# A change to a kernel

A Trainium2 kernel in raw Bass. Each change is traced through the code before it is run; then its result is given, and at the end why.

## The inputs

From the reference program:

~~~python
D_MODEL = 1024
BATCH = 1
SEQ = 256
DEPTH = 2
HEAD_DIM = 64
DIL_PAIRS = ((128, 1), (512, 4), (2048, 16))
N_DIL_GROUPS = len(DIL_PAIRS)
DIL_HEADS_PER_GROUP = 4
DIL_HEADS = N_DIL_GROUPS * DIL_HEADS_PER_GROUP
SB_HEADS = 4
DIL_WIDTH = DIL_HEADS * HEAD_DIM
SB_WIDTH = SB_HEADS * HEAD_DIM
DIL_OUT_WIDTH = DIL_HEADS_PER_GROUP * HEAD_DIM
N_BRANCHES = 2
IN_COLS = 3 * DIL_WIDTH + 3 * SB_WIDTH + N_BRANCHES * D_MODEL
D_FF = 2816
CONV_WIDTH = 3
ROPE_THETA = 500000.0
ROPE_DIM = HEAD_DIM // 4
Q_BLOCK = 128
NORM_EPS = 1e-5
MAX_POS_OFFSET = 4096
MASK_VALUE = -1e30
CHUNK = 64
N_MEM = 256
EPS = 1e-6
NEG_INF = -1e30
H_A = 8
DH_A = 64
D_LAT = 128
H_IDX = 8
DH_IDX = 64
TOPK_MAX = 256
H_B = 4
DH_B = 64
H_C = 16
H_C_KV = 2
G_C = H_C // H_C_KV
DH_C = 64
WINDOW = 128
WIN_CHUNKS = WINDOW // CHUNK
BAND = (WIN_CHUNKS + 1) * CHUNK
H_X = 4
DH_X = 64
D_FF_2 = 4 * D_MODEL
N_BUCKETS = 32
MAX_DIST = 1024
H_BIAS = H_A + H_B + H_C
N_EVEN = (DEPTH + 1) // 2
N_ODD = DEPTH // 2
def setup_inputs(seed=0):
    out = dict(first_inputs(seed))
    for name, value in second_inputs(seed + 1).items():
        if name != "x":
            out[name + "_2"] = value
    return out
def setup_inputs(seed=0):
    import zlib
    import numpy as np
    out = dict(_drawn_inputs(seed))
    spreads = {}
    factors = {'od_sinks_2': 8.0}
    for name, (base, spread) in spreads.items():
        noise = np.random.default_rng([zlib.crc32(name.encode()), seed]).standard_normal(out[name].shape)
        drawn = base * np.exp(spread * noise) if base else spread * noise
        out[name] = __import__('jax').numpy.asarray(drawn.astype(out[name].dtype))
    for name, factor in factors.items():
        out[name] = (out[name] * factor).astype(out[name].dtype)
    return out
~~~

## The kernel

This version passes the check below. Parts that the changes do not touch are left out, as marked.

~~~python
from contextlib import ExitStack
import concourse.bass as bass
import numpy as np
from concourse import mybir
F32 = mybir.dt.float32
F32R = mybir.dt.float32r
BF16 = mybir.dt.bfloat16
I32 = mybir.dt.int32
ALU = mybir.AluOpType
ACT = mybir.ActivationFunctionType
AX = mybir.AxisListType
P = 128
TT = 2
SEQ = TT * P
D = 1024
KD = D // P
DEPTH = 2
HD = 64
DIL = (1, 4, 16)
# ... lines 20 to 27 stand in the diff
FF2 = 4096
MB = 256
NMB = FF2 // MB
EV_COLS = 2760
# ... lines 32 to 67 left out
HALF = CH // 2
HL = 4
# ... lines 70 to 72 left out
BAND_SKEW = 16
# ... lines 74 to 76 left out
def shape_constants():
# ... lines 78 to 96 left out
    for qt in range(TT):
        nk = P * (qt + 1)
        for g in range(NG):
            gap = (qt * P + i)[:, None] - np.arange(nk)[None, :]
            ok = (gap >= 0) & (gap <= DIL_WINDOW[g]) & (gap % DIL[g] == 0)
            at = (0, 3 * P)[qt] + g * nk
            m[:, at:at + nk] = BIG * ~ok
    return c, m
class Plan:
    def __init__(self):
        self.chunks = []
        self.jobs = {}
        self.landed = []
        self.slot_total = [0] * RAW
        self.groups = {}
        self.by_number = []
        self.n_act = self.n_dve = 0
    def job(self, key, pieces):
        ids = []
        for kc, n, srcs in pieces:
            s = len(self.chunks) % RAW
            self.slot_total[s] += 16 * len(srcs)
            ids.append(len(self.chunks))
            self.chunks.append((kc, n, srcs))
            self.landed.append(self.slot_total[s])
        self.jobs[key] = ids
# ... lines 123 to 125 left out
        self.groups[key] = len(self.by_number)
        self.by_number.append((mode, self.n_act, self.n_dve))
def build_network(nc, a, out):
    plan = Plan()
    def rows(w, k0, kc, c0, n):
        return w[k0 * P:(k0 + kc) * P, c0:c0 + n].rearrange("(k p) n -> p k n", p=P)
    def wide(w, c0, n, ks=(0, KD // 2)):
        return [(KD // 2, n, [(0, n, rows(w, k, KD // 2, c0, n))]) for k in ks]
    def tall(w, r0, k):
        return [(2, D, [(0, D, rows(w, r0 // P + j, 2, 0, D))]) for j in range(0, k, 2)]
    plan.group("gains", "act")
    for l in range(DEPTH):
# ... lines 138 to 140 left out
        if l == 0:
            plan.group("conv", "act")
            plan.group("bias", "act")
# ... lines 144 to 150 stand in the diff
            plan.group(("y1", l, g), "split" if g == "b" else "dve")
        plan.job(("pb", l), tall(a["w_proj_b"][l], 0, 2))
        plan.job(("pa", l), tall(a["w_proj_a"][l], 0, 2))
        for g in range(4):
            plan.group(("mix", l, g), "split")
        for j in range(2):
            plan.job(("out1", l, j), wide(a["w_out"][l], 512 * j, 512))
        for g in range(4):
            plan.group(("xf", l, g), "split")
        def up(b):
            w = a["w_up"][l]
            plan.job(("up", l, b), [(KD, FB, [(0, FB, rows(w, 0, KD, c0 + b * FB, FB))]) for c0 in (0, FF1)])
# ... lines 163 to 198 left out
        for tt in range(TT):
            plan.group(("ox", l, tt), "split")
        plan.job(("wo", l), tall(a["xa_wo_2"][l], 0, 2))
        for tt in range(TT):
# ... lines 203 to 224 left out
    GAINS_AT = 8 * (FF1 // P)
# ... lines 226 to 231 left out
    with ExitStack() as ctx:
        def sb(name, shape, dt=F32):
            return ctx.enter_context(nc.sbuf_tensor(name, shape, dt))
        def sem(name):
            return ctx.enter_context(nc.semaphore(name))
        cst = sb("cst", [P, C_COLS])
        raw = sb("raw", [P, RAW, CH])
        whi = sb("whi", [P, HL, HALF], F32R)
        wlo = sb("wlo", [P, HL, HALF], F32R)
        x = sb("x", [P, TT, D])
        act2 = sb("act2", [P, KD, 2, SEQ], F32R)
        ahi, alo = act2[:, :, 0, :], act2[:, :, 1, :]
        mhi = sb("mhi", [P, KD, SEQ], F32R)
        mlo = sb("mlo", [P, KD, SEQ], F32R)
# ... lines 246 to 263 left out
        ps = ctx.enter_context(nc.psum_tensor("ps", [P, 8, 512], F32))
# ... lines 265 to 268 left out
        gates = region[:, 0:4096].rearrange("p (t n) -> p t n", t=TT)
# ... lines 270 to 326 left out
        lo_done = sem("lo_done")
        pe_out = sem("pe_out")
        pe_grp = sem("pe_grp")
        grp_act = sem("grp_act")
# ... lines 331 to 337 left out
        mean_ready = sem("mean_ready")
        chain = sem("chain")
        act_chain = sem("act_chain")
# ... lines 341 to 346 stand in the diff
        q0_ready = sem("q0_ready")
        q1_ready = sem("q1_ready")
        wo_out = sem("wo_out")
# ... lines 350 to 360 left out
        attended_hi = sem("attended_hi")
        attended_lo = sem("attended_lo")
# ... lines 363 to 417 left out
        def dilated_units():
            us = []
            for qt in range(TT):
                nk = P * (qt + 1)
                for h in range(HG):
# ... lines 423 to 428 left out
                    at = (0, 3 * P)[qt]
# ... lines 430 to 512 left out
        for key in [k for l in range(DEPTH) for k in (("mix", l), ("ffn", l))] + [("final", 0)] + \
# ... lines 514 to 518 left out
        by_columns = [k for l in range(DEPTH) for k in (("pa", l), ("down", l, NFB - 1))]
        by_columns += [("w2", l, NMB - 1) for l in range(DEPTH)]
        def wait_product(eng, key, tt, c=1):
            if c == 0 and key in by_columns:
                eng.wait_ge(cols_out, TT * by_columns.index(key) + tt + 1)
            else:
                eng.wait_ge(pe_out, 4 * plan.jobs[key][-1] + 3 + tt)
        def wait_cross_out(eng, l, tt, c):
            if tt == c == 1:
# ... lines 528 to 535 stand in the diff
            return ps[:, b0:b0 + 2, 0:SEQ], ps[:, b0:b0 + 2, SEQ:512]
        def two(t):
            return t.rearrange("p (f n) -> p f n", f=2)
        def row_at(key, l):
# ... lines 540 to 560 left out
        attended, spread, shares = o_nat[:, 0, 0:512], o_nat[:, 1, 0:512], o_nat[:, 0, 512:1024]
# ... lines 562 to 569 left out
        def step_of(first, u, d):
            at = first + (768 * (u % 2) if d["wide"] else SEQ * (u % 4))
# ... lines 572 to 580 left out
        def turned(u, d):
            if d["wide"]:
                return ps[:, 4:6, :].rearrange("p b n -> p (b n)")[:, 0:d["w"]]
            at = d["w"] * (u % 2)
# ... lines 585 to 589 left out
        def values_of(u, d, pair=False):
            if d["wide"]:
                at = 3072 + 768 * (u % 2)
                return work[:, at:at + d["w"]]
            at = 3072 + 512 * (u // 2 % 3)
            if pair:
                return work[:, at:at + pair_width(d)]
            at += d["w"] * (u % 2)
            return work[:, at:at + d["w"]]
        def bank_of(key):
            if key[0] == "qk2" and key[2] in (2, 3):
                return {2: 7, 3: 3}[key[2]]
            if key[0] == "qkx" and key[2] == 2:
# ... lines 603 to 608 stand in the diff
                return (6, 2)[key[2] - 2]
            if key[0] == "xm":
                return (4, 5, 2, 3)[key[3]]
            return 4 + plan.groups[key] % 2
        def group_ready(eng, key):
            eng.wait_ge(pe_grp, plan.groups[key] + 1)
        @block.sync
        def _(sp):
            sp.dma_start(ident, a["cst"][:, C_ID:C_ID + P]).then_inc(ident_in, 16)
            x_src = a["x"][0].rearrange("(t p) d -> p t d", p=P)
            first = plan.chunks[0][2][0][2]
            kh, h = KD // 4, HALF
            sp.dma_start(raw[:, 0, 0:512], first[:, 0, :]).then_inc(first_block_in, 16)
            sp.dma_start(x[:, :, 256:512], x_src[:, :, 256:512]).then_inc(x_mid_in, 16)
            sp.dma_start(raw[:, 0, 512:h], first[:, 1, :]).then_inc(first_half_in, 16)
            sp.dma_start(raw[:, 0, h:CH].rearrange("p (k n) -> p k n", k=kh), first[:, kh:2 * kh, :]).then_inc(landed[0], 16)
# ... lines 625 to 628 left out
            for n in range(2, NCH):
# ... lines 630 to 641 left out
                if n >= RAW:
                    sp.wait_ge(hi_done, 2 * (n - RAW + 1))
                    sp.wait_ge(lo_done, 2 * (n - RAW + 1))
# ... lines 645 to 656 left out
        def _(pool):
# ... lines 658 to 675 left out
            def band_load(h0, n, i):
                at = BAND_SKEW * i
                src = bass.AP(band_dram.tensor, h0 * line + P - 1 - at, [[PITCH, BAND_SKEW], [line, n], [1, SEQ]])
                pool.dma_start(band[at:at + BAND_SKEW, 0:n, :], src).then_inc(band_in, 16)
# ... lines 680 to 683 left out
            for l in range(DEPTH):
                root(("x1", l), 2)
                if l == 0:
                    pool.dma_start(dil_mask, a["masks"]).then_inc(mask_in, 16)
                    pool.dma_start(gate_bias, a["b_gate"][0].partition_broadcast(P)).then_inc(bgate_in, 16)
                    pool.wait_ge(grp_act, plan.by_number[plan.groups["bias"]][1])
# ... lines 690 to 693 left out
                    pool.wait_ge(gate_pre, 2 * NGC)
# ... lines 695 to 698 left out
                if l == DEPTH - 1:
                    pool.wait_ge(pe_grp, plan.groups["mix", l, 3] + 1)
# ... lines 701 to 768 left out
        def _(pe):
            def half_chunk(n, h, hi, lo, k0, outs, first, final, stream=None, at=(0, 0), middle=None):
                kc, cols, _ = plan.chunks[n]
                kh, m = kc // 2, 2 * n + h
                if stream:
                    place = stream["place"]((k0 + (h + 1) * kh - 1) // 2)
                    stream["need"](place)
                pe.wait_ge(lo_done, m + 1)
                wh = whi[:, m % HL, 0:kh * cols].rearrange("p (k n) -> p k n", k=kh)
                wl = wlo[:, m % HL, 0:kh * cols].rearrange("p (k n) -> p k n", k=kh)
                for tt in range(TT):
                    rows_ = slice(tt * P, tt * P + P)
                    for k in range(kh):
                        kx = k0 + h * kh + k
                        for c0, w, bank in outs[tt]:
                            o = ps[:, bank, at[tt]:at[tt] + w]
                            nc.tensor.matmul(o, hi[:, kx, rows_], wh[:, k, c0:c0 + w], start=first and h == 0 and k == 0 and (tt == 0 or at[1] == 0),
                                             stop=False)
                        for c0, w, bank in outs[tt]:
                            o = ps[:, bank, at[tt]:at[tt] + w]
                            nc.tensor.matmul(o, hi[:, kx, rows_], wl[:, k, c0:c0 + w], start=False, stop=False)
                        for c0, w, bank in outs[tt]:
                            o = ps[:, bank, at[tt]:at[tt] + w]
                            mm = nc.tensor.matmul(o, lo[:, kx, rows_], wh[:, k, c0:c0 + w], start=False,
                                                  stop=final and h == 1 and k == kh - 1 and (tt == 1 or at[1] == 0))
                    mm.then_inc(pe_out, 1)
                    if middle and tt == 0:
                        middle()
                if stream:
                    stream["turn_to"](place + stream["ahead"])
            def turned_half(n, h, bank0, stream=None):
# ... lines 800 to 803 left out
                pe.wait_ge(lo_done, m + 1)
                kh, cols = KD // 2, 2 * P
                wh = whi[:, m % HL, :].rearrange("p (k n) -> p k n", k=kh)
                wl = wlo[:, m % HL, :].rearrange("p (k n) -> p k n", k=kh)
                step = 2 if stream else kh
                for k0 in range(0, kh, step):
                    if stream and k0:
                        stream["need"](place(2 * h + 1))
                    for f in range(2):
# ... lines 813 to 817 left out
                        for k in range(k0, k0 + step):
                            kx = kh * h + k
                            mm = nc.tensor.matmul(top, wl[:, k, w], act2[:, kx, 0], start=False, stop=kx == KD - 1)
                        if k0 + step == kh:
                            mm.then_inc(pe_out, 1)
# ... lines 823 to 825 left out
            def spread_row(key, l):
                pe.wait_ge(rstd_ready, rs_count[key, l])
                for tt in range(TT):
                    i = NORM[key, l]
                    mm = nc.tensor.transpose(ps[:, 0, tt * P:tt * P + P], rstd[:, i, tt:tt + 1].to_broadcast([P, P]), ident)
                mm.then_inc(row_out, 1)
            def wide_job(key, hi, lo, banks, n=512, stream=None, before={}, ks=(0, KD // 2), middles={}, skip=0):
                ids = plan.jobs[key]
                for j, i in enumerate(ids):
                    for h in range(2):
                        if 2 * j + h < skip:
                            continue
                        if 2 * j + h in before:
# ... lines 839 to 845 stand in the diff
                        if c == 0:
                            pe.wait_ge(lo_done, m + 1)
                        wh, wl = (w[:, m % HL, 512 * c:512 * c + 512] for w in (whi, wlo))
                        for tt in range(TT):
                            xh, xl = (t[:, k0 + h, tt * P:tt * P + P] for t in (hi, lo))
                            o = ps[:, bank(tt, c), :]
                            nc.tensor.matmul(o, xh, wh, start=first and h == 0, stop=False)
                            nc.tensor.matmul(o, xh, wl, start=False, stop=False)
                            mm = nc.tensor.matmul(o, xl, wh, start=False, stop=h == 1)
                            if c == 1:
# ... lines 856 to 861 stand in the diff
                for tt in range(TT):
                    for c in range(2):
                        o = ps[:, bank(tt, c), :]
                        for h in range(2):
                            m = 2 * n + h
                            if tt == c == 0:
                                pe.wait_ge(lo_done, m + 1)
                            wh, wl = (w[:, m % HL, 512 * c:512 * c + 512] for w in (whi, wlo))
                            xh, xl = (t[:, k0 + h, tt * P:tt * P + P] for t in (hi, lo))
                            nc.tensor.matmul(o, xh, wh, start=False, stop=False)
                            nc.tensor.matmul(o, xh, wl, start=False, stop=False)
                            mm = nc.tensor.matmul(o, xl, wh, start=False, stop=h == 1)
                            if c == 1:
                                if h == 1:
# ... lines 876 to 889 stand in the diff
                        half_chunk(i, h, hi, lo, k0 + 2 * j, outs, first and j == 0, final and j == len(ids) - 1, stream)
                        if between and 2 * j + h == len(ids) - 1:
                            between()
            def group_bank(key):
                back = 4 if key[0] == "xm" else 2
                t = plan.groups[key]
# ... lines 896 to 902 left out
            def turn_blocks(key, srcs):
                bank = group_bank(key)
                for j, src in enumerate(srcs):
                    mm = nc.tensor.transpose(bank[:, j * P:j * P + P], src, ident)
                mm.then_inc(pe_grp, 1)
# ... lines 908 to 910 left out
            def stream(tag, l, src, ready, gs=(0, 1, 2, 3), spares=(0, 0, 0), ahead=2):
                turned, waited = [0], [0]
                def turn_to(i):
# ... lines 914 to 922 left out
                def need(i):
                    while waited[0] <= i:
                        turn_to(waited[0] + ahead - 1)
                        if waited[0] == 0 and spares[1]:
                            spare(spares[1], spares[2])
                        pe.wait_ge(grp_dve, plan.by_number[plan.groups[tag, l, gs[waited[0]]]][2])
# ... lines 929 to 932 left out
            def attention_steps(key):
# ... lines 934 to 949 left out
                def turn(i):
# ... lines 951 to 955 left out
                    for b in range(d["w"] // P):
                        at = b * P
                        mm = nc.tensor.transpose(turned(u, d)[:, at:at + P], step_of(1536, u, d)[:, at:at + P], ident)
                    mm.then_inc(at_x, 1)
                def turn_joint(i):
# ... lines 961 to 964 left out
                    for b in range(d["w"] // P):
                        at = b * P
                        mm = nc.tensor.transpose(turned(u, d)[:, at:at + P], step_of(1536, u, d)[:, at:at + P], ident)
                    mm.then_inc(at_x, 2)
                def values(i):
# ... lines 970 to 975 left out
                    mm.then_inc(at_o, 2 if d["joint"] else 1)
                def column_values(i):
# ... lines 978 to 986 left out
                    mm.then_inc(at_o, 2)
# ... lines 988 to 998 left out
            def attention(key, each=None):
                us = units_of[key]
                wide_units = us[-1]["w"] > SEQ
                scores, turn, values = attention_steps(key)
                n = len(us)
                if wide_units:
                    for i in range(n + WIDE_LAG + 1):
                        if i < n and i % 2 == 0:
                            scores(i)
                        j = i - WIDE_LAG - 2
                        if j >= 0 and j % 2 == 0:
                            values(j)
                        if WIDE_LAG <= i < n + WIDE_LAG - 1:
                            turn(i - WIDE_LAG)
                        if each:
                            each(i)
                    return
                for i in range(0, n + 2 * PAIR_LAG + 2, 2):
                    if i < n:
                        scores(i)
                    if 2 * PAIR_LAG <= i < n + 2 * PAIR_LAG:
                        turn(i - 2 * PAIR_LAG)
                    if 2 * PAIR_LAG + 2 <= i:
                        values(i - 2 * PAIR_LAG - 2)
                    if each:
                        each(i)
                        each(i + 1)
            def memory_stream(l):
                return stream("mem", l, o_nat, lambda h: pe.wait_ge(mem_in, 16 * (l + 1)))
# ... lines 1028 to 1035 left out
            for k in range(KD):
                mm = nc.tensor.transpose(bank[:, 2 * k:2 * k + 2], first_rows[:, k * P:k * P + P], ident[0:2, 0:2])
            mm.then_inc(pe_grp, 1)
            def turn_conv(part):
# ... lines 1040 to 1049 left out
                for k in range(KD):
                    mm = nc.tensor.transpose(bank[:, GAINS_AT + k * n:GAINS_AT + (k + 1) * n], gain_rows[:, k * P:k * P + P], ident[0:n, 0:n])
                mm.then_inc(pe_grp, 1)
# ... lines 1053 to 1055 left out
            sx = stream("x1", 0, x, lambda h: pe.wait_ge((x_in, x_rest_in)[h], 16))
            def first_half():
                def block(hi, w, k, start=False):
                    for tt in range(TT):
                        mm = nc.tensor.matmul(ps[:, yb(tt, 0), :], hi[:, k, tt * P:tt * P + P], w[:, 0, 512 * k:512 * k + 512], start=start, stop=False)
                        if w is wlo and k == 1:
                            mm.then_inc(pe_out, 1)
# ... lines 1063 to 1072 left out
                block(ahi, wlo, 0)
                pe.wait_ge(x_mid_in, 16)
                sx["turn_to"](1)
                pe.wait_ge(grp_dve, nd)
                block(alo, whi, 0)
                pe.wait_ge(hi_done, 1)
                block(ahi, whi, 1)
                block(alo, whi, 1)
                pe.wait_ge(lo_done, 1)
                block(ahi, wlo, 1)
            for l in range(DEPTH):
                def turn_qk(g):
# ... lines 1085 to 1095 stand in the diff
                    if l == 0 and j == 0:
                        first_half()
                    between = {h + 1: lambda h=h: turn_conv(h) for h in range(3)} if l == 0 and j == 1 else {}
                    wide_job(("in1", l, j), ahi, alo, [yb(0, j), yb(1, j)], stream=sx if j == 0 else None, before=between, skip=int(l == 0 and j == 0))
# ... lines 1100 to 1109 left out
                pe.wait_ge(grp_act, plan.by_number[plan.groups["qk1", l, 7]][1])
                pe.wait_ge(grp_dve, plan.by_number[plan.groups["qk1", l, 6]][2])
# ... lines 1112 to 1118 left out
                for h in range(HG):
                    pe.wait_ge(sb_keep, HG * l + h + 1)
                    keep = sbk(h)
                    c = ps[:, h, 0:384]
                    nc.tensor.matmul(c[:, 0:P], tri, keep[:, 0:P], start=True, stop=True)
                    nc.tensor.matmul(c[:, P:SEQ], tri, keep[:, P:SEQ], start=True, stop=False)
# ... lines 1125 to 1130 stand in the diff
                    def head_out(i, q0, q1):
                        return bank[i * HD:(i + 1) * HD, SEQ * (h // 2) + q0:SEQ * (h // 2) + q1]
                    def value(i, s):
# ... lines 1134 to 1136 left out
                    for i in range(2):
                        mm = nc.tensor.matmul(head_out(i, P, SEQ), value(i, 1), sba(h + i)[:, SEQ:384], start=False, stop=True)
                mm.then_inc(pe_grp, 1)
                for f in (6, 7):
                    gate_half(f)
                def turn_shares():
                    bank = group_bank(("y1", l, "a"))
                    pe.wait_ge(spread_ready, l + 1)
                    wait_copied(pe, first_unit["dil", l] + len(units_of["dil", l]) - 1)
                    for b in range(2):
                        for qt in range(TT):
# ... lines 1148 to 1154 stand in the diff
                        h = (i - n) // 2
                        if h == 0:
                            pe.wait_ge(at_t, first_unit["dil", l] + n)
                        half_chunk(plan.jobs["pb", l][0], h, mhi, mlo, 2, [[(0, 512, yb(tt, 0)), (512, 512, yb(tt, 1))] for tt in range(TT)], True, True,
                                   middle=(lambda: turn_head(n - 1)) if h == 0 else None)
# ... lines 1160 to 1172 stand in the diff
                         middles={1: lambda: sm["turn_to"](2)}, before={2: lambda: sm["turn_to"](3)})
                wide_job(("out1", l, 1), mhi, mlo, [yb(0, 1), yb(1, 1)], before={2: lambda: sf["turn_to"](1)})
                def up(b, stream=None):
# ... lines 1176 to 1178 left out
                    turned_chunk(na, 6, stream)
# ... lines 1180 to 1182 left out
                def down(b):
                    pe.wait_ge(ulo, NFB * l + b + 1)
                    tall_job(("down", l, b), mhi, mlo, 2 * (b % 4), lambda tt, c: yb(tt, c), b == 0, b == NFB - 1,
                             inside=(lambda: sx["turn_to"](1)) if l + 1 < DEPTH else None)
# ... lines 1187 to 1192 left out
                if l == DEPTH - 1:
                    pe.wait_ge(b_sum, NFB * DEPTH)
                    sm = memory_stream(0)
# ... lines 1196 to 1202 left out
            for l in range(DEPTH):
# ... lines 1204 to 1212 left out
                def taken(*k):
                    pe.wait_ge(grp_act, plan.by_number[plan.groups[(k[0], l) + k[1:]]][1])
                def even_group(k):
# ... lines 1216 to 1234 left out
                    elif k[0] == "idx":
# ... lines 1236 to 1239 left out
                        for i in range(2):
                            h = 4 * (g // 2) + g % 2 + 2 * i
                            b = half(h)
                            mm = nc.tensor.matmul(bank[:, i * SEQ:i * SEQ + nk], qiT[b:b + 64, h // 2, qt * P:qt * P + P],
                                                  kicT[b:b + 64, 0, 0:nk], start=True, stop=True)
                        mm.then_inc(pe_grp, 1)
                    elif k[0] == "ka":
# ... lines 1247 to 1249 left out
                        for b in range(2):
                            mm = nc.tensor.matmul(bank[:, b * SEQ:(b + 1) * SEQ], ukT[:, 2 * k[1] + b, :], kicT[:, 1, :], start=True, stop=True)
                        mm.then_inc(pe_grp, 1)
# ... lines 1253 to 1280 left out
                if even:
# ... lines 1282 to 1299 left out
                    so = stream("o2", l, o_nat, lambda h: pe.wait_ge(o_ready, o_counts["dsa", l]) if h else pe.wait_ge(diff_ready, TT * (l // 2 + 1)),
                                O2_GROUPS[0])
                    attention(("even", l), even_waits)
# ... lines 1303 to 1449 left out
        def _(act):
# ... lines 1451 to 1456 left out
            def split_half(m_last):
                while n_split[0] <= min(m_last, 2 * NCH - 1):
                    m = n_split[0]
                    n, h = divmod(m, 2)
                    kc, cols, _ = plan.chunks[n]
                    w = kc // 2 * cols
                    if m == 0:
                        act.wait_ge(first_half_in, 16)
                        nc.scalar.copy(whi[:, 0, 512:w], raw[:, 0, 512:w]).then_inc(hi_done, 1)
                        n_split[0] += 1
                        continue
                    elif m == 2:
                        act.wait_ge(second_half_in, 16)
                    elif h == 0 or m in (1, 3):
                        act.wait_ge(landed[n % RAW], plan.landed[n])
                    if m >= HL:
                        act.wait_ge(pe_out, 2 * (m - HL + 1))
                    nc.scalar.copy(whi[:, m % HL, 0:w], raw[:, n % RAW, h * w:h * w + w]).then_inc(hi_done, 1)
                    n_split[0] += 1
            def split_to(n):
                split_half(2 * n + 1)
            def product(key, tt, c=1):
                wait_product(act, key, tt, c)
# ... lines 1480 to 1484 left out
            def stream_hi(tag, l, hi, row=None, gs=range(4), col=None):
                for g in gs:
# ... lines 1487 to 1489 left out
                    if col is not None:
                        nc.scalar.activation(hi[:, 2 * g:2 * g + 2, :], two(bank), ACT.Copy, scale=col).then_inc(grp_act, 1)
                    elif row is None:
                        nc.scalar.copy(hi[:, 2 * g:2 * g + 2, :], two(bank)).then_inc(grp_act, 1)
# ... lines 1494 to 1501 left out
            def blocks(t, b0, n=2):
                return t[:, b0:b0 + n, :].rearrange("p b n -> p (b n)")
            def attention(key, each=None):
                us, u0 = units_of[key], first_unit[key]
                n, wide_units = len(us), us[-1]["wide"]
                slots = 2 if wide_units else 4
                def exponents(i):
                    u, d = u0 + i, us[i]
                    act.wait_ge(at_t, u + 1)
                    if u >= slots:
                        act.wait_ge(at_x, u - slots + 1)
                    s = d["slot"]
                    nc.scalar.activation(step_of(1536, u, d), step_of(0, u, d), ACT.Exp, scale=-1.0,
                                         bias=low[:, d["qt"], s:s + 1], accum_out=den[:, d["qt"], s:s + 1]).then_inc(at_e, 1)
                if wide_units:
                    for i in range(n + WIDE_LAG):
                        if each:
                            each(i)
                        if i < n:
                            exponents(i)
                        j = i - WIDE_LAG
                        if j >= 0 and copied_by[u0 + j][0] == "act":
                            act.wait_ge(at_x, u0 + j + 1)
                            if u0 + j - j % 2:
                                act.wait_ge(at_o, u0 + j - j % 2)
                            nc.scalar.copy(values_of(u0 + j, us[j]), turned(u0 + j, us[j])).then_inc(at_ya, 1)
                    return
                for i in range(0, n + 2 * PAIR_LAG, 2):
                    if each:
                        each(i)
                        each(i + 1)
                    j = i - 2 * PAIR_LAG
                    if j >= 0 and copied_by[u0 + j][0] == "act":
                        act.wait_ge(at_x, u0 + j + 2)
                        act.wait_ge(at_o, u0 + j - 4)
                        nc.scalar.copy(values_of(u0 + j, us[j], True), turned_pair(u0 + j, us[j])).then_inc(at_ya, 1)
                    if i < n:
                        exponents(i)
                        exponents(i + 1)
            def spread_row(key, l):
                act.wait_ge(row_out, row_at(key, l))
                nc.scalar.copy(rstd_row, ps[:, 0, 0:SEQ]).then_inc(row_ready, 1)
# ... lines 1544 to 1559 left out
            nc.scalar.copy(ident_b[:], ident).then_inc(ident_b_ready, 1)
            group_ready(act, "gains")
            nc.scalar.copy(gains[:, :, 0:2], ps[:, bank_of("gains"), 0:2 * KD].rearrange("p (k r) -> p k r", k=KD)).then_inc(grp_act, 1)
            act.wait_ge(grp_act, plan.by_number[plan.groups["gains"]][1])
            def take_conv():
# ... lines 1565 to 1570 left out
                nc.scalar.activation(band_rows, ps[0:NBIAS, 4 + plan.groups["bias"] % 2, :], ACT.Copy, scale=-1.0).then_inc(grp_act, 1)
            for l in range(DEPTH):
                m0 = 2 * plan.jobs["in1", l, 0][0]
                if l == 0:
                    act.wait_ge(first_block_in, 16)
                    nc.scalar.copy(whi[:, 0, 0:512], raw[:, 0, 0:512]).then_inc(first_hi, 1)
# ... lines 1577 to 1582 left out
                f0 = 2 * plan.jobs["gate", l, 0][0]
# ... lines 1584 to 1594 left out
                split_half(f0 + 5)
# ... lines 1596 to 1600 left out
                split_half(f0 + 6)
                for h in range(HG):
                    act.wait_ge(sb_arg, HG * l + h + 1)
                    nc.scalar.activation(sba(h), sba(h), ACT.Exp).then_inc(sb_att, 1)
# ... lines 1605 to 1620 stand in the diff
                stream_hi("xf", l, ahi, row=gain_row["xf", l], gs=(0, 1))
                split_half(n0 + 7)
                stream_hi("xf", l, ahi, row=gain_row["xf", l], gs=(2, 3))
                def low_a(b):
# ... lines 1625 to 1629 left out
                    nc.scalar.copy(two(low_part), halves_of(6)[1]).then_inc(a_low, 1)
                def low_b(b):
# ... lines 1632 to 1635 left out
                    nc.scalar.copy(two(low_part), halves_of(4)[1]).then_inc(b_low, 1)
                for b in range(NFB):
# ... lines 1638 to 1652 left out
                    nc.scalar.copy(blocks(mhi, 2 * (b % 4)), ut).then_inc(uhi, 1)
                n0 = 2 * plan.jobs["down", l, NFB - 1][-1]
                if l == DEPTH - 1:
                    memory_hi(0, n0)
                    act.wait_ge(x_ready, x_count("ffn", l))
                    nc.scalar.activation(junk2[:, D:], x[:, 1, :], ACT.Square, scale=D ** -0.5, accum_out=ss[:, NORM["final",], 1:2]).then_inc(ss_ready, 1)
# ... lines 1659 to 1858 left out
        def _(dve):
# ... lines 1860 to 1870 left out
            def split_half(m_last):
                while n_split[0] <= min(m_last, 2 * NCH - 1):
                    m = n_split[0]
                    n, h = divmod(m, 2)
                    kc, cols, _ = plan.chunks[n]
                    w = kc // 2 * cols
                    dve.wait_ge(hi_done, m + 1)
                    if m == 0:
                        nc.vector.tensor_tensor(wlo[:, 0, 512:w], raw[:, 0, 512:w], whi[:, 0, 512:w].bitcast(F32), ALU.subtract).then_inc(lo_done, 1)
                        n_split[0] += 1
                        continue
                    nc.vector.tensor_tensor(wlo[:, m % HL, 0:w], raw[:, n % RAW, h * w:h * w + w],
                                            whi[:, m % HL, 0:w].bitcast(F32), ALU.subtract).then_inc(lo_done, 1)
                    n_split[0] += 1
            def split_to(n):
                split_half(2 * n + 1)
            def product(key, tt, c=1):
                wait_product(dve, key, tt, c)
# ... lines 1889 to 1909 left out
            def blocks(t, b0, n=2):
                return t[:, b0:b0 + n, :].rearrange("p b n -> p (b n)")
# ... lines 1912 to 2027 left out
            for l in range(DEPTH):
                m0 = 2 * plan.jobs["in1", l, 0][0]
                if l == 0:
                    dve.wait_ge(first_hi, 1)
                    nc.vector.tensor_tensor(wlo[:, 0, 0:512], raw[:, 0, 0:512], whi[:, 0, 0:512].bitcast(F32), ALU.subtract).then_inc(first_lo, 1)
                for g in range(4):
                    if l == 0 or g >= 2:
                        stream_lo("x1", l, ahi, alo, row=gain_row["x1", l], gs=(g,))
# ... lines 2036 to 2041 left out
                def take_qk(g):
                    key = ("qk1", l, g)
                    group_ready(dve, key)
                    if g in (0, 2, 6):
# ... lines 2046 to 2056 stand in the diff
                for j in range(QKV1 // 512):
                    split_half(2 * plan.jobs["in1", l, j][-1] + 5)
                    if j == 2:
                        if l == 0:
                            dve.wait_ge(grp_act, plan.by_number[plan.groups["conv"]][1])
# ... lines 2062 to 2070 left out
                        nc.vector.tensor_tensor(x1, rt[:, 0], rt[:, 1], ALU.subtract)
                        nc.vector.tensor_tensor(x2, rt[:, 2], rt[:, 3], ALU.add).then_inc(rope_done, 1)
                    if j >= 3:
                        take_qk(2 * j - 6)
                take_qk(6)
# ... lines 2076 to 2116 stand in the diff
                nc.vector.tensor_copy(shares, group_bank(key)).then_inc(grp_dve, 1)
                dve.wait_ge(grp_dve, plan.by_number[plan.groups[key]][2])
                dve.wait_ge(at_o, first_unit["dil", l] + len(units_of["dil", l]))
                nc.vector.tensor_tensor(attended, ps[:, 6, :], shares, ALU.mult).then_inc(o_ready, 2)
                def gate_b(c, tt):
                    product(("pb", l), tt)
                    gt = gates[:, tt, D + 512 * c:D + 512 * c + 512]
                    return mark(nc.vector.tensor_tensor(gt, ps[:, yb(tt, c), :], gt, ALU.mult))
                def gate_a(c, n):
                    for tt in range(TT):
                        product(("pa", l), tt, c)
                        o = o_nat[:, tt, 512 * c:512 * c + 512]
                        n = mark(nc.vector.tensor_tensor(o, ps[:, 4 + 2 * c + tt, :], gates[:, tt, 512 * c:512 * c + 512], ALU.mult))
                    after(n)
                    for tt in range(TT):
                        o = o_nat[:, tt, 512 * c:512 * c + 512]
                        nc.vector.tensor_tensor(o, o, gates[:, tt, D + 512 * c:D + 512 * c + 512], ALU.add).then_inc(mixed, 1)
                dve.wait_ge(attended_hi, l + 1)
                nc.vector.tensor_tensor(blocks(mlo, 0), attended, blocks(mhi, 0).bitcast(F32), ALU.subtract).then_inc(attended_lo, 1)
# ... lines 2136 to 2150 stand in the diff
                        product(("out1", l, j), tt)
                        xs = x[:, tt, 512 * j:512 * j + 512]
                        ins = nc.vector.tensor_tensor(xs, xs, ps[:, yb(tt, j), :], ALU.add)
# ... lines 2154 to 2158 left out
                stream_lo("xf", l, ahi, alo, row=gain_row["xf", l], gs=(0, 1))
# ... lines 2160 to 2200 left out
                def low_up(b):
# ... lines 2202 to 2204 left out
                    nc.vector.tensor_tensor(blocks(mlo, 2 * (b % 4)), ut, blocks(mhi, 2 * (b % 4)).bitcast(F32), ALU.subtract).then_inc(ulo, 1)
# ... lines 2206 to 2247 left out
                        nc.vector.scalar_tensor_tensor(out=x[:, tt, cs], in0=x[:, tt, cs], scalar=rstd[:, NORM["final",], tt:tt + 1],
                                                       in1=gain_b[:, cs], op0=ALU.mult, op1=ALU.mult).then_inc(x_ready, 1)
# ... lines 2250 to 2655 left out
~~~

## The check

Each version is built for the chip and then run in the instruction-level simulator with its race detector on. The run must end, and the outputs must be finite and agree with the reference within bounds. A version can fail by a data race, a semaphore race, a deadlock, NaN or inf, wrong values, a read of memory that it has not written, or a refusal by the build. The simulator fills memory that was never written with NaN and refuses most reads of bytes that still belong to an earlier tile.

## Change 1, to the kernel above

~~~diff
--- before.py
+++ after.py
@@ -20,8 +20,9 @@
 DIL_WINDOW = (128, 512, 2048)
 NG, HG = 3, 4
 QKV1 = 3072
-GC = 256
+GC = 512
 NGC = 2 * D // GC
+GATE_HALVES = 4 * NGC
 FF1 = 2816
 FB = 256
 NFB = FF1 // FB
@@ -144,7 +145,7 @@
         for j in range(QKV1 // 512):
             plan.job(("in1", l, j), wide(w, 512 * j, 512))
         for i in range(NGC):
-            plan.job(("gate", l, i), [(KD, GC, [(0, GC, rows(w, 0, KD, QKV1 + GC * i, GC))])])
+            plan.job(("gate", l, i), wide(w, QKV1 + GC * i, GC))
         for g in range(8):
             plan.group(("qk1", l, g), "act" if g % 2 else "dve")
         for g in ("b", "a"):
@@ -341,6 +342,7 @@
         rope_done = sem("rope_done")
         trig_arg = sem("trig_arg")
         trig_done = sem("trig_done")
+        gate_tile = sem("gate_tile")
         gate_pre = sem("gate_pre")
         gate_done = sem("gate_done")
         q_out = sem("q_out")
@@ -528,8 +530,12 @@
                 eng.wait_ge(pe_out, 4 * plan.jobs["wo", l][0] + 4)
             else:
                 eng.wait_ge(wo_out, 3 * l + 2 * tt + c + 1)
-        def gate_bank(l, c):
-            return 9 - plan.groups["y1", l, "b"] % 2 - 4 if c in (1, 3) else 7
+        def gate_bank(c, tt):
+            return ((7, 6), (5, 4), (7, 5), (7, 7))[c][tt]
+        def gates_taken(l, c, tt):
+            return TT * (NGC * l + c) + tt + 1
+        def heads_split(i, last):
+            return {4: 15, 5: 15, 6: 15, 7: last}.get(i, 10 + i)
         def wait_turned(eng, n, f=1):
             eng.wait_ge(pe_out, 4 * n + 3 + f)
         def halves_of(b0):
@@ -603,6 +609,8 @@
                 return 5
             if key[0] == "ox":
                 return key[2]
+            if key[0] == "y1" and key[2] == "b":
+                return 6
             if key[0] == "o2" and key[1] % 2 and key[2] < 2:
                 return (6, 2)[key[2]]
             if key[0] == "o2" and key[1] % 2 == 0 and key[2] >= 2:
@@ -839,7 +847,7 @@
                             before[2 * j + h]()
                         half_chunk(i, h, hi, lo, ks[j], [[(0, n, banks[tt])] for tt in range(TT)], j == 0, j == len(ids) - 1, stream,
                                    middle=middles.get(2 * j + h))
-            def column_chunk(n, hi, lo, k0, bank, first, inside=None):
+            def column_chunk(n, hi, lo, k0, bank, first, inside=None, last=None):
                 for c in range(2):
                     for h in range(2):
                         m = 2 * n + h
@@ -856,6 +864,8 @@
                                 mm.then_inc(pe_out, 1)
                             elif h == 1:
                                 mm.then_inc(cols_out, 1)
+                            if last and c == h == 1 and tt == 0:
+                                last()
                         if inside and c == 1 and h == 0:
                             inside()
             def tile_chunk(n, hi, lo, k0, bank):
@@ -876,14 +886,14 @@
                                     mm.then_inc(pe_out, 3 - 2 * tt)
                             elif h == 1:
                                 mm.then_inc(cols_out, 1)
-            def tall_job(key, hi, lo, k0, bank, first, final, between=None, stream=None, inside=None):
+            def tall_job(key, hi, lo, k0, bank, first, final, between=None, stream=None, inside=None, last=None):
                 ids = plan.jobs[key]
                 for j, i in enumerate(ids):
                     if key == ("w2", DEPTH - 1, NMB - 1) and i == ids[-1]:
                         tile_chunk(i, hi, lo, k0 + 2 * j, bank)
                         continue
                     if key in by_columns and i == ids[-1]:
-                        column_chunk(i, hi, lo, k0 + 2 * j, bank, first and j == 0, inside)
+                        column_chunk(i, hi, lo, k0 + 2 * j, bank, first and j == 0, inside, last)
                         continue
                     outs = [[(0, 512, bank(tt, 0)), (512, 512, bank(tt, 1))] for tt in range(TT)]
                     for h in range(2):
@@ -1085,11 +1095,34 @@
                     c0 = 2 * P * g if g < 6 else 2304 + 2 * P * (g - 6)
                     turn_blocks(("qk1", l, g), [proj[:, tt, c0 + b * P:c0 + (b + 1) * P] for b in range(2) for tt in range(TT)])
                 def gate_half(f):
-                    c, h = divmod(f, 2)
-                    if h == 0 and c:
-                        pe.wait_ge(gate_pre, 2 * (NGC * l + (c if c > 4 else c - 1)))
-                    bank = gate_bank(l, c)
-                    half_chunk(plan.jobs["gate", l, c][0], h, ahi, alo, 0, [[(0, GC, bank)], [(0, GC, bank)]], True, True, None, (0, GC))
+                    c, q = divmod(f, 4)
+                    if c == NGC - 1:
+                        gate_tiles(q)
+                        return
+                    if f == 8:
+                        pe.wait_ge(gate_pre, gates_taken(l, 1, 0))
+                    j, h = divmod(q, 2)
+                    half_chunk(plan.jobs["gate", l, c][j], h, ahi, alo, j * (KD // 2), [[(0, GC, gate_bank(c, tt))] for tt in range(TT)], j == 0, j == 1)
+                def gate_tiles(f):
+                    c = NGC - 1
+                    tt, part = divmod(f, 2)
+                    bank = gate_bank(c, tt)
+                    if part == 0:
+                        pe.wait_ge(gate_pre, gates_taken(l, c, 0) if tt else gates_taken(l, c - 1, 0))
+                    for q in (2 * part, 2 * part + 1):
+                        m = 2 * plan.jobs["gate", l, c][0] + q
+                        if tt == 0:
+                            pe.wait_ge(lo_done, m + 1)
+                        wh, wl = (w[:, m % HL, :].rearrange("p (k n) -> p k n", k=2) for w in (whi, wlo))
+                        for k in range(2):
+                            xh, xl = (t[:, 2 * q + k, tt * P:tt * P + P] for t in (ahi, alo))
+                            nc.tensor.matmul(ps[:, bank, :], xh, wh[:, k, :], start=q == k == 0, stop=False)
+                            nc.tensor.matmul(ps[:, bank, :], xh, wl[:, k, :], start=False, stop=False)
+                            mm = nc.tensor.matmul(ps[:, bank, :], xl, wh[:, k, :], start=False, stop=q == 3 and k == 1)
+                        if tt:
+                            mm.then_inc(pe_out, 2)
+                        elif q == 3:
+                            mm.then_inc(gate_tile, 1)
                 for j in range(QKV1 // 512):
                     if j >= 2:
                         pe.wait_ge(ev_act, evs_act(l, j - 2))
@@ -1125,6 +1158,7 @@
                     nc.tensor.matmul(c[:, P:SEQ], ones, keep[:, SEQ:384], start=False, stop=True)
                     nc.tensor.matmul(c[:, SEQ:384], tri, keep[:, SEQ:384], start=True, stop=True).then_inc(sb_sum, 1)
                 gate_half(5)
+                pe.wait_ge(gate_pre, gates_taken(l, 0, 1))
                 bank = group_bank(("y1", l, "b"))
                 for h in range(0, HG, 2):
                     pe.wait_ge(sb_att, HG * l + h + 2)
@@ -1148,7 +1182,7 @@
                             mm = nc.tensor.transpose(bank[:, SEQ * b + P * qt:SEQ * b + P * qt + P], spread[:, SEQ * qt + P * b:SEQ * qt + P * b + P], ident)
                     mm.then_inc(pe_grp, 1)
                 def between_heads(i):
-                    if 8 + i < 2 * NGC:
+                    if 8 + i < GATE_HALVES:
                         gate_half(8 + i)
                     n = len(units_of["dil", l])
                     if i in (n, n + 2):
@@ -1160,13 +1194,17 @@
                         if h == 0:
                             turn_shares()
                     if i == 1:
+                        pe.wait_ge(gate_pre, gates_taken(l, 1, 1))
+                    if i == 3:
                         pe.wait_ge(grp_dve, plan.by_number[plan.groups["y1", l, "b"]][2])
+                    if i == 5:
+                        pe.wait_ge(gate_pre, gates_taken(l, 2, 1))
                 _, turn_head, _ = attention_steps(("dil", l))
                 attention(("dil", l), between_heads)
                 pe.wait_ge(attended_lo, l + 1)
                 pe.wait_ge(gate_pre, 2 * NGC * (l + 1))
-                tall_job(("pa", l), mhi, mlo, 0, lambda tt, c: 4 + 2 * c + tt, True, True)
                 sm = stream("mix", l, o_nat, lambda h: pe.wait_ge(mixed, 4 * l + 2 * h + 2), ahead=1)
+                tall_job(("pa", l), mhi, mlo, 0, lambda tt, c: 4 + 2 * c + tt, True, True, last=lambda: sm["turn_to"](0))
                 sm["turn_to"](1)
                 sf = stream("xf", l, x, x_half(x_count("mix", l)))
                 wide_job(("out1", l, 0), mhi, mlo, [yb(0, 0), yb(1, 0)], stream=sm,
@@ -1605,16 +1643,16 @@
                 split_half(f0 + 10)
                 take(("y1", l, "b"), blocks(mhi, 2))
                 split_half(f0 + 11)
-                attention(("dil", l), each=lambda i: split_half(f0 + 10 + i))
+                attention(("dil", l), each=lambda i: split_half(f0 + heads_split(i, 16)))
                 act.wait_ge(gate_pre, 2 * NGC * (l + 1))
                 for c0 in (D, 0):
                     nc.scalar.activation(gates[:, :, c0:c0 + D], gates[:, :, c0:c0 + D], ACT.Sigmoid).then_inc(gate_done, 1)
                 act.wait_ge(o_ready, o_counts["dil", l])
                 nc.scalar.copy(blocks(mhi, 0), attended).then_inc(attended_hi, 1)
-                split_half(f0 + 2 * NGC + 4)
-                split_half(f0 + 2 * NGC + 5)
+                split_half(f0 + GATE_HALVES + 4)
                 stream_hi("mix", l, mhi, gs=(0, 1))
-                split_half(f0 + 2 * NGC + 7)
+                split_half(f0 + GATE_HALVES + 5)
+                split_half(f0 + GATE_HALVES + 7)
                 stream_hi("mix", l, mhi, gs=(2, 3))
                 n0 = 2 * plan.jobs["out1", l, 1][0]
                 split_half(n0 + 3)
@@ -2046,11 +2084,14 @@
                         nc.vector.tensor_scalar(blocks(qT, 2 * g), group_bank(key), -SCALE, None, ALU.mult).then_inc(grp_dve, 1)
                     else:
                         nc.vector.tensor_copy(blocks(qT, 2 * g), group_bank(key)).then_inc(grp_dve, 1)
-                def gate_out(c):
+                def gate_out(c, tiles=range(TT)):
                     at = slice(GC * c, GC * (c + 1))
-                    for tt in range(TT):
-                        dve.wait_ge(pe_out, 4 * plan.jobs["gate", l, c][0] + 4)
-                        nc.vector.scalar_tensor_tensor(out=gates[:, tt, at], in0=ps[:, gate_bank(l, c), GC * tt:GC * (tt + 1)],
+                    for tt in tiles:
+                        if c == NGC - 1 and tt == 0:
+                            dve.wait_ge(gate_tile, l + 1)
+                        else:
+                            product(("gate", l, c), tt)
+                        nc.vector.scalar_tensor_tensor(out=gates[:, tt, at], in0=ps[:, gate_bank(c, tt), :],
                                                        scalar=rstd[:, NORM["x1", l], tt:tt + 1], in1=gate_bias[:, at],
                                                        op0=ALU.mult, op1=ALU.add).then_inc(gate_pre, 1)
                 f0 = 2 * plan.jobs["gate", l, 0][0]
@@ -2076,41 +2117,42 @@
                 split_half(f0 + 4)
                 dve.wait_ge(bgate_in, 16 * (l + 1))
                 dve.wait_ge(rstd_ready, rs_count["x1", l])
-                gate_out(0)
                 for h in range(HG):
                     dve.wait_ge(sb_z, HG * l + h + 1)
                     n = mark(nc.vector.tensor_tensor(sbz(h), ps[:, h, 0:384], cst[:, C_SBM:C_SBM + 384], ALU.add))
                     after(n)
                     nc.vector.scalar_tensor_tensor(out=sba(h), in0=sbz(h), scalar=-1.0, in1=sbz(h), op0=ALU.mult, op1=ALU.max).then_inc(sb_abs, 1)
                 split_half(f0 + 5)
-                gate_out(1)
                 for h in range(HG):
                     dve.wait_ge(sb_ln, HG * l + h + 1)
                     nc.vector.scalar_tensor_tensor(out=sbk(h), in0=sbz(h), scalar=0.0, in1=sba(h), op0=ALU.min,
                                                    op1=ALU.subtract).then_inc(sb_keep, 1)
                 split_half(f0 + 6)
+                gate_out(0)
                 for h in range(HG):
                     dve.wait_ge(sb_sum, HG * l + h + 1)
                     nc.vector.tensor_tensor(sba(h), ps[:, h, 0:384], sbz(h), ALU.subtract).then_inc(sb_arg, 1)
-                split_half(f0 + 7)
-                gate_out(2)
                 split_half(f0 + 10)
                 lo_of(("y1", l, "b"), mhi, mlo, 2)
-                gate_out(3)
+                gate_out(1)
                 split_half(f0 + 11)
                 if l == 0:
                     dve.wait_ge(mask_in, 16)
                 def between(i, after=False):
                     n = len(units_of["dil", l])
                     if i == n and not after:
+                        split_half(f0 + 16)
                         dve.wait_ge(at_e, first_unit["dil", l] + n)
                         nc.vector.reciprocal(rden[:, :, 0:HG], den[:, :, 0:HG]).then_inc(share_ready, 1)
-                        gate_out(3 + i // 2)
+                        split_half(f0 + 17)
+                        gate_out(3, (1,))
                     if after != (i >= n):
                         return
-                    if 0 < i < n and i % 2 == 0:
-                        gate_out(3 + i // 2)
-                    split_half(f0 + 10 + i)
+                    if i == 4:
+                        gate_out(2)
+                    if i == 6:
+                        gate_out(3, (0,))
+                    split_half(f0 + heads_split(i, 15))
                 attention(("dil", l), between, lambda i: between(i, True))
                 key = ("y1", l, "a")
                 group_ready(dve, key)
@@ -2136,15 +2178,15 @@
                 dve.wait_ge(gate_done, 2 * l + 1)
                 gate_b(0, 0)
                 n = gate_b(0, 1)
-                split_half(f0 + 2 * NGC + 4)
-                gate_b(1, 0)
+                split_half(f0 + GATE_HALVES + 4)
                 dve.wait_ge(gate_done, 2 * l + 2)
                 gate_a(0, n)
-                split_half(f0 + 2 * NGC + 5)
+                gate_b(1, 0)
                 stream_lo("mix", l, mhi, mlo, gs=(0, 1))
+                split_half(f0 + GATE_HALVES + 5)
                 n = gate_b(1, 1)
                 gate_a(1, n)
-                split_half(f0 + 2 * NGC + 7)
+                split_half(f0 + GATE_HALVES + 7)
                 stream_lo("mix", l, mhi, mlo, gs=(2, 3))
                 def add_out(j):
                     for tt in range(TT):
~~~

### Trace

1. The hunks, in order.
 - GC goes 256→512, so NGC = 2048/512 = 4 and GATE_HALVES = 16.
 - Each gate job becomes two chunks of KD//2 = 4 k-blocks by 512 columns.
 - A semaphore `gate_tile` is added. `gate_bank(c, tt)` returns c0 (7,6), c1 (5,4), c2 (7,5), c3 (7,7). `gates_taken` and `heads_split` are new.
 - Group ("y1", l, "b") is pinned to bank 6.
 - `column_chunk` and `tall_job` get `last`.
 - PE: `gate_half` is rewritten and `gate_tiles` is new, with added waits on `gate_pre` before the y1 b group and in `between_heads`. The mix stream is created before "pa".
 - ACT: the split schedule moves.
 - DVE: `gate_out` moves and takes tiles; the splits and gate_b order move.

2. Chunk counts. Before, 8 gate jobs of one chunk (8 k-blocks × 256 = 2048 columns) gave 8 chunks and 16 halves. After, 4 jobs of 2 chunks (4 × 512 = 2048) give 8 chunks and 16 halves. The raw slot and whi half (1024) sizes are the same. The pool's `gate_pre` wait `2 * NGC` becomes 8; `gate_out` increments TT × 4 = 8 per layer. The later `2 * NGC * (l + 1)` waits agree. The order of increments is c0t0, c0t1, c1t0, c1t1, c2t0, c2t1, c3t0, c3t1, so `gates_taken(l,c,tt)` = 2(4l+c)+tt+1 is right.

3. PE order of halves. f = 0..5 are issued before y1 b (0 to 4 partly in left-out lines, 5 shown), then 6 and 7, then 8+i in heads. c0 is f 0..3, c1 4..7, c2 8..11 and c3 12..15. Half order 0..15 matches ring order m. Each `half_chunk` increments `pe_out` twice, once per tt.

4. `gate_tiles` counts. f=12 (q=0) gives tt 0 part 0, halves 0,1; f=13 gives tt 0 part 1, halves 2,3; f=14 gives tt 1 part 0; f=15 gives tt 1 part 1. For tt=1 each half gives `pe_out` += 2, total 8 over four halves, equal to 4 halves × 2. For tt=0, `gate_tile` += 1 once per layer at q==3, matching `dve.wait_ge(gate_tile, l + 1)`. The four halves 12..15 occupy exactly HL = 4 slots until tt=1 is done. ACT for m = f0+16 needs `pe_out` ≥ 2(f0+13), reached after tt=1 half 0. The wait at tt==0 covers tt 1.

5. `product(("gate", l, c), tt)` waits for 4·last_chunk + 3 + tt. The last chunk n has halves 2n and 2n+1; before them `pe_out` is 4n. Half 2n gives 4n+2, then half 2n+1 tt=0 gives 4n+3 and tt=1 gives 4n+4. Correct for c 0..2. For c3, tt=1 the last increment takes 4n+2 to 4n+4, so 4n+4 is met only at the end. Correct.

6. Does ACT/DVE supply halves in time? At f=12 (i=4) and f=13 (i=5), PE wants halves 12..15 early. ACT: before attention it splits to f0+11, then `heads_split(i)` gives i=0:10, 1:11, 2:12, 3:13, 4:15, 5:15, 6:15, 7:16. With units: HG=4 heads, TT=2, so n=8 units; one qt is wide (3·256=768) and one is 384. The units end in `us[-1]["w"] > SEQ`, so the wide path applies. ACT calls `each(i)` before `exponents(i)`. For i=4 ACT splits 14 and 15, needing `pe_out` ≥ 2(12), i.e. halves through 11. PE issues half 11 in `each(3)` and half 10 in `each(2)`.

7. Does PE reach `each(3)` without `exponents(4)`? PE at i=2 runs `scores(2)`, giving units 2,3, and turn(i−WIDE_LAG). For WIDE_LAG at least 1, turns reach unit 3−WIDE_LAG by then, so `exponents(4)` is not wanted. No cycle. ACT i=7: half 16 needs `pe_out` ≥ 2(f0+13), produced by the first loop trip of f=14, in PE `each(6)`. `exponents(7)` follows half 16. PE at i=6 needs scores 6 and turn(6−WIDE_LAG), which needs exponents ≤5. Before f=14, `gate_pre` ≥ gates_taken(l,3,0) needs DVE `gate_out(3,(0,))` at DVE `between(6)`.

8. DVE before i=6: for i<n `between` acts when after is False, before the unit's DVE work presumably. At i=6 `gate_out(3,(0,))` waits `gate_tile`, from f=13 in PE `each(5)`. PE i=5 needs turn(5−WIDE_LAG) and no scores. At PE i=4, `scores(4)` gives units 4,5, and f=12 waits `gates_taken(l,2,0)`, from DVE `between(4)`, whose `product` c2 needs f=11 in `each(3)`. Then i==5 waits `gates_taken(l,2,1)`, also from `between(4)`. PE `each(4)` needs nothing from DVE i≥5 unless the turn requires it. Consistent.

9. After the heads: DVE at i=n does `split_half(f0+16)`; ACT half 16 comes in its i=7. It then waits `at_e` for all n, needs `exponents(7)`. Then `split_half(f0+17)` needs ACT's `hi_done` for 17. ACT's calls after i=7 fall to `10+i`: i=8 gives 18 (if n + WIDE_LAG > 8). Half 17 needs `pe_out` ≥ 2(f0+14), i.e. tt=1's second half in f=14, and half 18 needs 2(f0+15), from f=15 in PE `each(7)`. PE `each(7)` comes after turn(7−WIDE_LAG), which needs exponents up to 6. Reached. `gate_out(3,(1,))` needs f=15. DVE then supplies at i≥n `after` splits 18 onward.

10. Does a later PE step need half 18 early? In `each(8)` i==n the pb chunk h=0 runs, on halves 16,17 at `lo_done`. DVE's 17 is issued at i=n before the reciprocal's follow-up. Before i=8, DVE's unit work i=7 needs scores 7, from PE i=6. ACT i=8 may ask `at_x` for j=8−WIDE_LAG after half 18; turn of that j is PE i=8, before `each(8)`. Does DVE i=8 wait ACT only on half 17 and `exponents(7)`? No: its `after` call splits half 18 too, which waits for ACT's half 18. ACT 19 at i=9 needs `pe_out` 2(f0+16), f=15. Fine. Half 20, split after the heads, needs half 16 consumed by pb h=0 in PE `each(8)`.

11. PSUM bank 7. c0 tt0 lives there until DVE takes it. f=8 (c2) opens bank 7 and waits only `gates_taken(l,1,0)` = c0 both plus c1 t0, so bank 5 for tt 1 is free too. Is y1 b in bank 6 guarded? c0 tt1's read is awaited by `gates_taken(l, 0, 1)`. The y1 b transfer is awaited at i==3, after `between_heads(3)` has issued f=11; then attention units in bank 6 follow.

12. Banks 4,5. `turned` uses `ps[:, 4:6]` for wide units and one smaller bank for narrow ones. Units come qt 0 first (4 narrow-width units, d["w"] = 384?), then wide. Since `dilated_units` loops qt outer, w is P·nk/P per group... `turned` narrow uses `d["w"]*(u%2)`, its bank left out. c1 tt1 in bank 4 is awaited at i==1, and c2 tt1 in bank 5 at i==5. Those points fit a narrow bank 4 with `turn` from i=2 and wide turns from i=6, if WIDE_LAG = 2. Unit 4's wide turn is then at i=6, after the i==5 wait. Values of units 0,1 start at i=4, in bank 6, after the i==3 wait. Scores of the banks 0–3 do not touch these.

13. c3 in bank 7: tt 0 start at f=12 after c2 tt0 taken; tt 1 after c3 tt0 taken. Each has its own `start` on q==k==0. In `half_chunk`, `at` default (0,0) makes `start` true for both tiles, in separate banks, and `stop` for both. Right for c0..c2.

14. pb: is bank yb clear? Unchanged. `pa` to banks 4..7 waits `gate_pre` 8(l+1). Now `last=lambda: sm["turn_to"](0)` runs inside `column_chunk` after c==h==1, tt==0. It writes a mix group in bank 4 + groups%2, or another pin. Group numbers: "mix" 0's turn needs `mixed` ≥ 4l+2 (c=0 half of both tiles), which DVE yields in `gate_a(0, n)` from `cols_out` values.

15. Does DVE reach `gate_a(0)` while PE waits inside pa's last chunk? `gate_a(0,n)` needs `product(("pa",l),tt,0)`, i.e. `cols_out`, incremented at c=0, h==1, earlier. It needs `gate_b(0,·)`, pb, and `split_half(f0+20)`. pa has halves f0+20..f0+23 (pb f0+16..19, two chunks each for pa and pb: k=2 gives one chunk `tall(…,0,2)`, j in range(0,2,2), one chunk). So pb is 16,17 and pa is 18,19; out1 starts at 20. The DVE split of 20 needs ACT 20, slot freed by pb half 16. Fine. pa's halves 18,19: ACT's attention loop supplies up to 10+i.

16. DVE `stream_lo("mix", gs=(0,1))` now precedes split 21 and gate_b(1,1). Group mix 1 is turned by `sm["turn_to"](1)` after pa, whose c=1 was finished for tt=1; no further half is needed. Its bank (4 or 5) is the banks of pa c=0, already read when `mixed` is 4l+2. Mix bank collision: c=0 uses banks 4,5 and c=1 uses 6,7; group on 4/5 only. Good. ACT: split 20, stream_hi mix(0,1), then 21, 23. Half 23 needs pa 19 complete; fine. PE out1 h=0 needs mix 0 and half 20; then, by `middles={1:...turn_to(2)}`, group 2 is turned in half 1's middle, needing `mixed` 4l+4. DVE gate_a(1) follows stream_lo and split 21, both available from PE's earlier work. gate_b(1,1) uses yb(1,1), its own bank.

17. gate_b(1,0) moved after gate_a(0): `gate_a` c=0 reads gates D+0..511 marked by n. For c=1, after(n) with n from gate_a's own last mark covers earlier marks in the same chain. `gate_b(1,0)` reads gates D+512 needing the first `gate_done`, already waited. Fine.

18. Sem races: `gate_tile` is incremented only by PE, waited by DVE. `pe_out` 3+tt waits are by one engine's increments. On `sbz` banks 0..3 versus gates 4..7: qk1 groups in banks 4/5 (7 and 6) are awaited by the shown `grp_act`, `grp_dve` lines before the stick-breaking; lines 1112 to 1118 hold the placement of gate_half 2..4. c0 uses 7 and 6, untouched by qk1 at 4/5; c1's f=4 writes 5 and 4 after the qk1 6,7 waits. Group y1 "a" takes 4 or 5, after `wait_copied` of the last unit. `attention` reading bank 6 uses pairing as before.

19. DVE order before heads: `gate_out(0)` now follows split f0+6, needs f=3. Then the `sb_sum` waits, `split_half(f0+10)` needs ACT up to 10, with halves 7..10 freed by PE f 3..6. PE f=6 lies after y1 b, whose values wait `sb_att` from ACT after `sb_arg`; the DVE's removed `split_half(f0+7)` is now inside 10, and PE needs half 7 only at f=7. `gate_out(1)` needs f=7, fine; PE f=8 needs it.

20. Forecast: counts, ring slots and bank guards all close. The riskiest new access is wide `turned` over banks 4 and 5 against c2's read of bank 5, closed by `gates_taken(l, 2, 1)` at i == 5. A residue lies in the left-out WIDE_LAG and the left-out narrow bank.

Verdict before the run: it passes the check (chance of passing: 72 in 100).

### Result

The version failed with a data race.

~~~text
RaceCondition: Single-core race (core 0)
WRITE(mhi) without proper synchronization with prior op READ(mhi) which is PE instruction #761, but this WRITE is only synchronized with PE instructions through #759.
Prior Instruction I-1804 :  PE Matmult out=[dt.float32@ps_set+3584:[[4096, 128], [1, 512]]] in=[dt.float32r@wlo_set+3584:[[4096, 128], [1, 512]], dt.float32r@mhi_set+384:[[2048, 128], [1, 128]]] start_tensor_calc=False stop_tensor_calc=False tile_size=(128, 128) tile_position=(0, 0) 
Current Instruction I-9476 : ACT TensorCopy wait:S[pe_grp]>=18 out=[dt.float32r@mhi_set:[[2048, 128], [1, 512]]] in=[dt.float32@ps_set+2560:[[4096, 128], [1, 512]]]  update:S[grp_act]++1
~~~

## Trying a fix

ACT's TensorCopy overwrites `mhi` blocks 0 and 1 from bank 5 (offset 2560) once `pe_grp` is at least 18; this is `stream_hi("mix", l, mhi, gs=(0, 1))` on its first group. The prior reader, PE #761, reads `mhi_set+384`, which is block 1, row tile 1, with `wlo_set+3584`, slot 3, second column half, into bank 7. It is the `xh, wl` matmul of the last tile of `pa`. The change's `last=lambda: sm["turn_to"](0)` runs after tile 0 of c == h == 1, so the group's increment, at #759, precedes tile 1's matmuls. Before the change that turn followed all of `pa`. The repair can hold the copy until tile 1 ends, `pe_out` at 4n + 4. A wait on ACT keeps the early turn, which moving the turn back would lose. `mlo` has the same hazard; its write very likely follows `grp_act`, as it subtracts the new `mhi`.

~~~diff
--- before.py
+++ after.py
@@ -1651,4 +1651,5 @@
                 nc.scalar.copy(blocks(mhi, 0), attended).then_inc(attended_hi, 1)
                 split_half(f0 + GATE_HALVES + 4)
+                product(("pa", l), 1)
                 stream_hi("mix", l, mhi, gs=(0, 1))
                 split_half(f0 + GATE_HALVES + 5)
~~~

`product(("pa", l), 1)` waits for `pe_out` at 4n + 4, which the last matmul of `pa` posts, so #761 and its neighbours precede the write. No cycle is seen: `pa` uses halves 18 and 19, already split, and the turn inside it needs only `mixed` from `gate_a(0, n)`, which needs nothing from ACT after this wait. No count changes. The risk is a second race among the moved gate banks that this one hid. Chance of passing: 77 in 100.

The patched version passed the check.

The run confirms that a wait on `pe_out` for the end of `pa` closes the reported race; the patched version was not run on a chip. The patch cures the fault. It gives up the overlap of ACT's copy of mix group 0 with tile 1, while the early transposes stay. Putting the turn back after `tall_job` would also mend it. That the `mlo` write follows `grp_act` was guessed from left-out lines, and no run tested it separately; the passing run reported no race on `mlo`.

## Why change 1 failed

A write must be ordered after every earlier read of the same bytes, and a wait on a semaphore that compute instructions increment orders only what came before the increments that it counts: the engine's earlier compute work and what that work had itself waited for. The race detector applies this rule, and the Trainium skill's architecture overview calls unsynchronised concurrent access a real hazard. Before the change, `pe_grp` for mix group 0 came after all of `pa` and so covered its reads of `mhi`. ACT's split of half f0+20 asks `pe_out` only for halves through f0+16, so it never covered them. A chip could feed overwritten values of `mhi`, which holds the activations, to the last matmuls (not run).

The trace in hindsight. Step 16 left the gap. Besides half and semaphore counts it checked only that the PSUM banks were free, although it listed ACT's `stream_hi` of groups 0 and 1 right after split 20. What it says of mix group 1 holds, but group 0 is turned earlier. Step 14 quoted the right position, "after c==h==1, tt==0", but looked only at the bank and at `mixed`. Both steps took the consumer's destination to be free.

The printed lines showed otherwise. `xh, xl` come from `(hi, lo)` at `k0 + h`, `pa` has `k0` = 0, and `nc.scalar.copy(hi[:, 2 * g:2 * g + 2, :], two(bank))` writes blocks 0 and 1 for g = 0. The patched version makes that copy wait for the end of `pa`.

Step 20's "counts, ring slots and bank guards all close" left out this SBUF buffer and placed the main risk in banks 4 and 5.

Step 10 has a slip that did not cause the failure: the `pb` call with h = 0 at i == n reads half 16 alone. Half 17 belongs to h = 1, at i == n + 2, since `h = (i - n) // 2`.

To carry over. When a producer's signal is moved ahead of other work on the same engine, check every buffer that the signal's consumer reads or writes against what that work writes or reads, not only the PSUM bank that the producer fills. Where they conflict and nothing else orders the two, the consumer needs a wait that covers that work.
